# A change to a kernel

A Trainium2 kernel in raw Bass. Each change is traced through the code before it is run; then its result is given, and at the end why.

## The inputs

From the reference program:

~~~python
D_MODEL = 1024
BATCH = 1
SEQ = 128
DEPTH = 2
DEC_BATCH = 1
DEC_SEQ = 512
PAST_LEN = 256
GRID_W = 64
HEAD_DIM = 64
W_A = D_MODEL // 4
W_B = D_MODEL // 2
W_C = D_MODEL - W_A - W_B
H_A = W_A // HEAD_DIM
HD_A = HEAD_DIM
RWKV_DECAY_LORA = 64
RWKV_ICLR_LORA = 64
RWKV_GATE_LORA = 128
DECAY_SCALE = 0.606531
H_B = W_B // HEAD_DIM
DV = HEAD_DIM
DK = HEAD_DIM // 2
ROPE_PAIRS = DK // 4
ROPE_BASE = 10000.0
Q_BLOCK = 128
LRU_BW = HEAD_DIM
LRU_BLOCKS = W_C // LRU_BW
CONV_W = 4
CONV_LEFT = 2
LRU_C = 8.0
PEER_HEADS = 8
PEER_N_KEYS = 128
PEER_TOPK = 16
PEER_DQ = 256
N_EXPERTS = PEER_N_KEYS ** 2
PEER_BLOCK = 128
D_IN = 3 * W_A + 3 * W_B + 2 * W_C
SPLIT_POINTS = (W_A, 2 * W_A, 3 * W_A, 3 * W_A + W_B, 3 * W_A + 2 * W_B, 3 * W_A + 3 * W_B, 3 * W_A + 3 * W_B + W_C)
RMS_EPS = 1e-6
GN_EPS = 64e-5
kernel_name = 'hybrid_diffusion_rwkv7_diffattn_rglru_peer_step'
~~~

The reference program's inputs, by name, type and shape:

~~~text
x_prompt: float32 [1, 128, 1024]
x_sample: float32 [1, 512, 1024]
c: float32 [1, 1024]
cache_k: float32 [1, 2, 8, 256, 64]
cache_v: float32 [1, 2, 8, 256, 64]
state_rwkv: float32 [1, 2, 2, 4, 64, 64]
state_lru: float32 [1, 2, 2, 256]
c_ctx: float32 [1024]
mod_w: float32 [2, 1024, 6144]
mod_b: float32 [2, 6144]
norm1_g: float32 [2, 1024]
norm2_g: float32 [2, 1024]
w_in: float32 [2, 1024, 2816]
w_out: float32 [2, 1024, 1024]
rwkv_w0: float32 [2, 2, 256]
rwkv_wA: float32 [2, 2, 1024, 64]
rwkv_wB: float32 [2, 2, 64, 256]
rwkv_a0: float32 [2, 2, 256]
rwkv_aA: float32 [2, 2, 1024, 64]
rwkv_aB: float32 [2, 2, 64, 256]
rwkv_gA: float32 [2, 1024, 128]
rwkv_gB: float32 [2, 128, 256]
rwkv_kk: float32 [2, 256]
rwkv_ka: float32 [2, 256]
rwkv_rk: float32 [2, 4, 64]
rwkv_ln_g: float32 [2, 256]
diff_lq1: float32 [2, 32]
diff_lk1: float32 [2, 32]
diff_lq2: float32 [2, 32]
diff_lk2: float32 [2, 32]
diff_subln_g: float32 [2, 64]
lru_conv_w: float32 [2, 4, 256]
lru_conv_b: float32 [2, 256]
lru_wa: float32 [2, 2, 4, 64, 64]
lru_ba: float32 [2, 2, 256]
lru_wx: float32 [2, 2, 4, 64, 64]
lru_bx: float32 [2, 2, 256]
lru_lambda: float32 [2, 2, 256]
peer_wq: float32 [2, 1024, 2048]
peer_keys: float32 [2, 8, 2, 128, 128]
peer_u: float32 [2, 16384, 1024]
peer_v: float32 [2, 16384, 1024]
final_norm_g: float32 [1024]
~~~

## The kernel

This version passes the check below. Parts that the changes do not touch are left out, as marked.

~~~python
import itertools
from contextlib import ExitStack
import numpy as np
import concourse.bass as bass
from concourse import mybir
F32 = mybir.dt.float32
U32 = mybir.dt.uint32
F32R = mybir.dt.float32r
BF16 = mybir.dt.bfloat16
F16 = mybir.dt.float16
ALU = mybir.AluOpType
ACT = mybir.ActivationFunctionType
AX = mybir.AxisListType
P = 128
D = 1024
DEPTH = 2
NS = 512
NPR = 128
NT = NS + NPR
TILES = NT // P
PAST = 256
GRID_W = 64
KC = D // P
HD = 64
CA = 2
HA = 4
HB = 8
CB = 4
DK = 32
CC = 2
DECAY_SCALE = 0.606531
CH = 64
PH = 8
TOPK = 16
NKEY = 128
# ... lines 36 to 40 left out
R0, K0, V0, Q0, B0, X0, G0, LW, LA, LG = 0, 2, 4, 6, 10, 14, 16, 18, 19, 20
NPROJ = 21
BH0, KH0 = X0, LW
VTOK = 768
CI = {}
# ... lines 46 to 51 left out
VI = {}
# ... lines 53 to 61 left out
        self.eng, self.sem, self.n = eng, sem, 0
# ... lines 63 to 74 left out
        self.nc, self.ctx, self.dram = nc, ctx, dram
        self.sems = []
        self.n = 0
    def sem(self, name):
        s = self.phase.enter_context(self.nc.semaphore(name))
        self.sems.append(s)
        return s
# ... lines 82 to 88 left out
            def _(pool):
                for x in self.gathers:
                    pool.dma_reset(range(x.num, x.num + 1))
                for a in runs:
                    b = a
                    while b in nums:
                        b += 1
                    pool.sem_clear(range(a, b))
        self.phase.close()
    def sb(self, st, name, shape, dt=F32):
        self.n += 1
        return st.enter_context(self.nc.sbuf_tensor(f"{name}_{self.n}", shape, dt))
# ... lines 101 to 153 left out
        self.ring, self.rows = places
# ... lines 155 to 215 left out
        def _(sync):
            sync.dma_start(g.keep[:, :], d["consts"][:, 0:NKEEP]).then_inc(loaded, 16)
            sync.dma_start(cond[:, :, :], d["cond"]).then_inc(loaded, 16)
            mod.load(sync, range(1))
            sync.dma_start(g.xT[:, :, :], d["x"]).then_inc(x_in, 16)
            mod.load(sync, range(1, DEPTH * NEARLY))
            load_ahead(g, sync, arrived, d["vecs"][0], lambda n: d["w_proj"][0, n])
            sync.wait_ge(arrived, 16 * (W_RING + 1))
        @block.vector
        def _(ve):
            ve.memset(g.scond[:, :, :], 0.0).then_inc(padded, 1)
            ve.memset(g.rms_eps, RMS_EPS)
            for i, eps in enumerate((SUB_EPS, GN_EPS)):
                ve.memset(g.eps[:, i:i + 1], eps)
            ve.wait_ge(loaded, 32)
            ve.tensor_reduce(g.groups[:, :], g.ident.rearrange("p (j m) -> p m j", m=MG)[:, 0:2, :], AX.X, ALU.add).then_inc(grouped, 1)
        @block.scalar
        def _(act):
            act.wait_ge(loaded, 32)
            act.wait_ge(padded, 1)
            nc.scalar.activation(g.scond[:, :, 0:2], cond[:, :, :], ACT.Silu).then_inc(silu, 1)
            for i in range(DEPTH * NEARLY + 1):
                mod.on_scalar(act, i)
                if i == 0:
                    act.wait_ge(x_in, 16)
                    nc.scalar.preload_act_table_set(LOG_EXP)
                    for kc in range(KC):
                        ahead.square(act, kc)
            ahead.root(act)
        @block.tensor
        def _(pe):
            pe.wait_ge(silu, 1)
            pe.wait_ge(grouped, 1)
            for i in range(DEPTH * NEARLY + 1):
                mod.on_tensor(pe, i)
                if i >= 1:
                    ahead.sum(pe, i - 1)
def mod_shifts(g, c, products, first, n, norm):
    v, ve = g.v, c.eng
# ... lines 255 to 258 left out
    i, name, part = norm
# ... lines 260 to 274 left out
        for bank, (a, b) in enumerate(((0, NS), (NS, NT))):
# ... lines 276 to 282 left out
def norm_programs(g, st, name, out, gain, shift, squares, low=None, kept=None, roots=None, chunks=None, ahead=False):
# ... lines 284 to 289 left out
    raw = (lambda kc: out[:, kc, :]) if low is None else (lambda kc: t[:, kc % 3, :]) if kept is None else (lambda kc: kept[:, kc, :])
# ... lines 291 to 316 left out
    def vector(ve, then=lambda kc: None):
# ... lines 318 to 334 left out
PROJ_RING = 3
W_RING = 4
VP = 2 * P
ROPE = 8
class Recurrence:
# ... lines 340 to 366 left out
    def convolve(self, ve, k, c):
# ... lines 368 to 370 left out
        for j in (0, 1, 3):
            for a, b in self.SEQS:
                to, of = (slice(a + 2 - j, b), slice(a, b - 2 + j)) if j < 2 else (slice(a, b - 1), slice(a + 1, b))
# ... lines 374 to 423 left out
        before = [x for x in range(4) if self.GATE_COLUMN[x] + 1 <= self.GATE_COLUMN[u] + (2 if root else 1)]
# ... lines 425 to 463 left out
def proj_stage(g, l, wb, gb):
    nc, d, R, W = g.nc, g.dram, PROJ_RING, W_RING
    NV = VTOK // VP
    w_in = [g.sem(f"proj_w_loaded{i}") for i in range(W)]
# ... lines 468 to 474 stand in the diff
                             lambda kc, c: g.modT[:, kc, c:c + 1], None, low=g.h2[1], ahead=True,
                             chunks=tmp[:, :, :, :].rearrange("p a b n -> p (a b n)")[:, 0:3 * NT].rearrange("p (s n) -> p s n", n=NT))
        raw = g.first_w
        hi = g.sb(st, "proj_hi", [P, W, KC, P], F32R)
        lo = g.sb(st, "proj_lo", [P, W, KC, P], F32R)
        cs = g.sb(st, "ropecs", [P, 2, NS])
# ... lines 481 to 483 left out
        def value_slots(i):
            pair = sorted((NPROJ + 2 * i + j) % W for j in range(2))
            return pair, slice(pair[0], pair[1] + 1, pair[1] - pair[0])
        def weights(n):
# ... lines 488 to 490 left out
            at = i * VP + value_slots(i)[0].index(n % W) * P
            return d["w_v"][l, :, :, at:at + P]
        def slot_free(eng, n):
            if n >= NPROJ + W:
                eng.wait_ge(vt_ready, TILES * ((n - W - NPROJ) // 2 + 1))
            elif n >= W:
                eng.wait_ge(ready, n - W + 1)
        NW = NPROJ + 2 * NV
        @block.gpsimd
        def _(pool):
            lru.zero_weights(pool)
            pool.wait_ge(loaded, 32)
            pool.wait_ge(taken, NPROJ)
            for c in range(ROPE):
                if c >= 2:
                    pool.wait_ge(added, c - 1)
                pool.tensor_tensor(tmp[:, 0, c % 2, :], g.proj[:, Q0 + c, 0:NS], cs[:, 0, :], ALU.mult).then_inc(cosd, 1)
        @block.sync
        def _(sync):
            lru.load(sync)
            at = CI["cos"][0]
            sync.dma_start(cs[:, :, :], d["consts"][:, at:at + 2 * NS]).then_inc(loaded, 16)
            sync.dma_start(perm[:, :], d["consts"][:, CI["perm"][0]:CI["perm"][0] + P]).then_inc(loaded, 16)
# ... lines 514 to 523 stand in the diff
                if n >= W:
                    act.wait_ge(w_in[n % W], 16 * (n // W))
                slot_free(act, n)
                nc.scalar.activation(hi[:, n % W, :, :], raw[:, n % W, :, :], ACT.Copy).then_inc(w_hi, 1)
            high(0)
            norm["scalar"](act, lambda kc: high(kc + 1) if kc + 1 < R else None)
            high(R)
            vectors.exps(act)
            for n in range(NPROJ):
                lru.on_scalar(act, n, taken, vectors)
                high(n + W)
            for n in range(NPROJ + W, NW):
                high(n)
            act.wait_ge(taken, NPROJ)
            nc.scalar.activation(g.proj[:, LW, :], g.proj[:, LW, :], ACT.Tanh)
            nc.scalar.activation(g.proj[:, LG, :], g.proj[:, LG, :], ACT.Sigmoid)
        @block.tensor
        def _(pe):
# ... lines 542 to 563 left out
            def rotate(c):
# ... lines 565 to 569 left out
                pe.matmul(g.ps[:, 2 * R + c % 2, :], perm[:, :], g.proj[:, Q0 + c, 0:NS], start=True, stop=True).then_inc(rot, 1)
            for i in range(NV):
                pe.wait_ge(w_lo, NPROJ + 2 * i + 2)
                at = value_slots(i)[1]
                for t in range(TILES):
                    n = i * TILES + t
                    bank = n % (2 * R)
                    if n < 2 * R:
                        pe.wait_ge(taken, NPROJ - R + bank // 2 + 1)
# ... lines 579 to 588 left out
        def _(ve):
            k = Counter(ve, steps)
            def low(n):
                ve.wait_ge(w_hi, n + 1)
                ve.tensor_tensor(lo[:, n % W, :, :], raw[:, n % W, :, :], hi[:, n % W, :, :].bitcast(F32), ALU.subtract).then_inc(w_lo, 1)
# ... lines 594 to 628 left out
        for bank, (a, b) in enumerate(((0, NS), (NS, NT))):
# ... lines 630 to 632 left out
def rwkv_prepare(g, l, keep, mod, wb, gb):
    nc, d, v = g.nc, g.dram, g.v
    ar, gt, pc = keep
# ... lines 636 to 638 left out
    moved, caches, out_done = g.sem("lru_moved"), g.sem("caches_loaded"), g.sem("cache_stored")
    with ExitStack() as st, nc.Block() as block:
# ... lines 641 to 643 left out
        e = g.outT[:, 0:CA + CB, :].rearrange("p (i j) n -> p i j n", i=2)
        sc = g.sb(st, "scan", [P, 2, NT])
        spare = [ar[:, 1, c, :, :, :].rearrange("p t a n -> p (t a n)") for c in range(CA)]
        squares, norms = [x[:, 0:NT] for x in spare], [x[:, NT:2 * NT] for x in spare]
        @block.sync
# ... lines 649 to 655 stand in the diff
            sync.dma_start(d["new_k"][l], g.proj[:, B0:B0 + CB, NS:NT]).then_inc(out_done, 16)
            sync.wait_ge(caches, 32)
            sync.wait_ge(out_done, 32)
        @block.tensor
        def _(pe):
            n = 0
            def sums(lhs, rhs):
                nonlocal n
                if n >= 10:
                    pe.wait_ge(kk_tk, n - 9)
                elif n >= 2:
                    pe.wait_ge(z_tk, n - 1)
                for bank, (x, y) in enumerate(((0, NS), (NS, NT))):
                    mm = pe.matmul(g.ps[:, 2 * (n % 2) + bank, 0:y - x], lhs, rhs[:, x:y], start=True, stop=True)
                mm.then_inc(zs, 1)
                n += 1
            for q in range(2):
                for dr in range(2):
                    rows = slice(dr * HD, (dr + 1) * HD)
                    for c in range(CA):
                        sums(wb[rows, q, c * P:(c + 1) * P], g.proj[rows, LW if q == 0 else LA, :])
            for c in range(CA):
                pe.wait_ge(sq, c + 1)
                sums(g.bones, squares[c])
            for c in range(CA):
                sums(gb[:, c * P:(c + 1) * P], g.proj[:, LG, :])
            for i in range(MODS_FIRST + 1):
                mod.on_tensor(pe, i)
        @block.scalar
        def _(act):
            for c in range(CC):
                nc.scalar.activation(g.outT[:, CA + CB + c, :], g.proj[:, G0 + c, :], ACT.Copy).then_inc(moved, 1)
# ... lines 688 to 709 left out
            for c in range(CA):
                n = 10 + c
                act.wait_ge(zs, n + 1)
                nc.scalar.activation(gt[:, c, :], g.flat[:, 1024 * (n % 2):1024 * (n % 2) + NT], ACT.Copy).then_inc(z_tk, 1)
# ... lines 714 to 721 left out
        def _(ve):
# ... lines 723 to 726 left out
            def log_sums(i):
# ... lines 728 to 735 left out
                ve.tensor_tensor(e[:, i % 2, 1, :], e[:, i % 2, 0, :], lw[:, i, :], ALU.subtract).then_inc(logs, 1)
# ... lines 737 to 786 left out
HOPS = ["pairs", "lower", "square1", "square2", "square3", "square4", "square5", "inverse",
        "rhs0", "sa0", "state0", "rhs1", "sa1", "state1"]
# ... lines 789 to 796 stand in the diff
    return sum(key_halves(i) for i in range(u)) + half + 1
def is_unit(u):
# ... lines 799 to 810 stand in the diff
    s_ready, m_ready, e_done, r_ready, scaled = (
        g.sem(x) for x in ("scores_ready", "row_max_ready", "exps_ready", "weights_ready", "second_scaled"))
    comb, t_ready = g.sem("probs_combined"), g.sem("probs_transposed")
    pt_ready, o_ready, o_taken = g.sem("probsT_ready"), g.sem("attn_out_ready"), g.sem("attn_out_taken")
    A, B, C, W, S = 0, 1, 2, 3, 4
    OUT = CA * P
    with ExitStack() as st, nc.Block() as block:
        mask = g.sb(st, "mask", [P, 2, 2 * CH])
        low = g.sb(st, "low", [P, 3, CH])
# ... lines 820 to 830 left out
        p = g.sb(st, "p", [P, 2, 2, 2, KH])
        pd = g.sb(st, "pd", [P, 2, 2 * KH])
# ... lines 833 to 838 stand in the diff
        def half(i, dr):
            return i if dr == 0 else 1 - i
        pair_sums = g.ps[:, A:B + 1, :].rearrange("p d (h a n) -> p d h a n", h=HA, a=2)
        by_unit = lambda bank: g.ps[:, bank, :].rearrange("p (u n) -> p u n", n=CH)
        half_bank = lambda bank, upper: g.ps[:, bank, OUT * upper:OUT * (upper + 1)].rearrange("p (c n) -> p c n", c=CA)
        def scores_of(u, c):
            b = S + 2 * c
            return g.ps[:, b:b + 2, 0:KH] if key_halves(u) == 2 else g.ps[:, b:b + 1, 0:P]
        def probs_of(u, c):
            return p[:, u % 2, c, :, :] if key_halves(u) == 2 else p[:, u % 2, c, 0:1, 0:P]
        def flat_probs(u, c):
            whole = p[:, u % 2, c, :, :].rearrange("p k n -> p (k n)")
# ... lines 851 to 864 stand in the diff
                sync.dma_start(d["new_rwkv"][l, h], sz[rows, :, :, h * HD:(h + 1) * HD]).then_inc(stored, 16)
        @block.tensor
        def _(pe):
            def bh(dr, c, t):
                return g.proj[:, BH0 + 2 * dr + c, t * P:(t + 1) * P]
# ... lines 870 to 878 left out
            def turn_keys(dr, t):
                for i, src in enumerate((bh, kh)):
                    for c in range(CA):
                        mm = pe.transpose(g.ps[:, (C, B)[dr], (2 * i + c) * P:(2 * i + c + 1) * P], src(dr, c, t), g.ident)
# ... lines 883 to 889 stand in the diff
                    for dr in range(2):
                        for c in range(CA):
                            for f in blocks:
                                for h in range(2):
                                    rows, at = slice(h * HD, (h + 1) * HD), (2 * dr + c) * 2 * CH
# ... lines 895 to 897 left out
                elif name == "lower":
                    for dr in range(2):
                        for c in range(CA):
                            for f in blocks:
                                for h in range(2):
                                    rows, at = slice(h * HD, (h + 1) * HD), (2 * dr + c) * CH
# ... lines 904 to 908 left out
                elif name.startswith("square") or name == "inverse":
# ... lines 910 to 928 left out
                    if name in XWITH:
                        for u in range(2 * HA):
                            for f in blocks:
                                at = u % HA * 2 * CH
# ... lines 933 to 941 left out
                    if name == "inverse":
                        for dr, c, h, rows in units:
                            col = c * P + h * HD
                            for i, f in enumerate(blocks):
                                at = half(i, dr) * CA * P + col
                                mm = pe.matmul(g.ps[f, B, at:at + HD], mk[f, dr, c, h, 0, :], g.vtok[f, ts[dr], col:col + HD], start=True, stop=True)
                        mm.then_inc(tok_ready, 1)
                else:
# ... lines 950 to 956 left out
                    elif name.startswith("sa"):
                        for c in range(CA):
                            for h in range(2):
                                at = c * P + h * HD
# ... lines 961 to 964 left out
                    else:
                        for c in range(CA):
                            to = [OUT + c * P + half(i, dr) * CH for dr in range(2)]
# ... lines 968 to 970 left out
                            for j in range(2):
                                for h in range(2):
                                    for dr in range(2):
                                        rows, at = slice(h * HD, (h + 1) * HD), c * P + h * HD
# ... lines 975 to 984 left out
            def scores(u):
# ... lines 986 to 988 left out
                rows = [slice((h % 2) * HD + c * DK, (h % 2) * HD + (c + 1) * DK) for c in range(2)]
                q = [g.proj[r, Q0 + h // 2, t * P:(t + 1) * P] for r in rows]
                keys = lambda r, a, b: g.proj[r, B0 + h // 2, a:b]
                if t == TILES - 1:
# ... lines 993 to 1004 stand in the diff
                if half_count(u, k) >= 2:
                    pe.wait_ge(pt_ready, half_count(u, k) - 1)
                if u >= 2:
                    pe.wait_ge(o_taken, u // 2)
                keys = half_keys(u, k)
                for j in range((keys.stop - keys.start) // P):
                    at = keys.start + j * P
# ... lines 1012 to 1032 left out
            for slot, (step, name) in enumerate(SLOTS):
                if slot:
                    pe.wait_ge(byv, slot)
# ... lines 1036 to 1040 left out
                if name in ("rhs0", "rhs1", "sa0", "sa1"):
                    fill(C)
                elif name == "state0":
# ... lines 1044 to 1050 stand in the diff
                else:
                    u, fresh = (2 * pair - 3, 2 * pair) if third == 0 else (2 * pair - 2, 2 * pair + 1)
                    if is_unit(u):
                        turn(u, 0)
                    if is_unit(fresh):
# ... lines 1056 to 1059 left out
        def _(act):
# ... lines 1061 to 1066 left out
            def scale_second(u):
                act.wait_ge(r_ready, u + 1)
                nc.scalar.activation(flat_probs(u, 1), flat_probs(u, 1), ACT.Copy, scale=sm[:, u % 2, 3:4]).then_inc(scaled, 1)
            def take_turned(u, k):
                keys = half_keys(u, k)
# ... lines 1072 to 1074 left out
                nc.scalar.activation(pt[:, u % 2, keys], g.ps[:, W, 0:keys.stop - keys.start], ACT.Copy).then_inc(pt_ready, 1)
            def take_keys(n):
                act.wait_ge(bt_ready, n)
                nc.scalar.activation(bt[:, (n - 1) % 2, :, :].rearrange("p i n -> p (i n)"), g.ps[:, (B, C)[n % 2], :], ACT.Copy).then_inc(bt_taken, 1)
            def take(slot, step, name):
                if name.startswith("square"):
                    act.wait_ge(ready, slot + 1)
                    n = int(name[6:])
                    if n == 1:
                        nc.scalar.activation(pw, by_unit(A), ACT.Copy).then_inc(bya, 1)
                        take_keys(2 * step + 2)
                    else:
                        nc.scalar.activation(pwt[:, (n + 1) % 2, :, :], by_unit(C), ACT.Copy).then_inc(bya, 1)
                elif name == "lower":
                    take_keys(2 * step + 1)
# ... lines 1090 to 1098 stand in the diff
                else:
                    u, fresh = (2 * pair - 3, 2 * pair) if third == 0 else (2 * pair - 2, 2 * pair + 1)
                    for k in both_halves(u):
                        take_turned(u, k)
                    if third == 0 and is_unit(fresh - 1):
                        scale_second(fresh - 1)
# ... lines 1105 to 1110 stand in the diff
            def masked(dst, dr, src):
                return ve.tensor_tensor(dst, src, mask[:, dr, :].unsqueeze(1).broadcast_to([P, CA, 2 * CH]), ALU.mult)
            def keys_masked(dr, h, bank, upper):
                return masked(mk[:, dr, :, h, :, :].rearrange("p c a n -> p c (a n)"), dr, half_bank(bank, upper))
# ... lines 1115 to 1171 left out
            def row_max(u, c):
                ve.wait_ge(s_ready, u + 1)
# ... lines 1174 to 1185 left out
            def out(u):
                h, t = UNITS[u]
                ve.wait_ge(o_ready, u // 2 + 1)
                ve.tensor_copy(g.outT[:, CA + h // 2, t * P:(t + 1) * P], g.ps[:, W, KH:KH + P]).then_inc(o_taken, 1)
# ... lines 1190 to 1193 left out
            for slot, (step, name) in enumerate(SLOTS):
                ve.wait_ge(ready, slot + 1)
                nx += name in XSUMS
                take(step, name, nx).then_inc(xsum if name in XWITH else byv, 1)
# ... lines 1198 to 1204 stand in the diff
                    if is_unit(2 * pair - 1):
                        weights(2 * pair - 1)
                elif third == 1:
                    if is_unit(2 * pair):
                        weights(2 * pair)
                    if is_unit(2 * pair - 1):
                        combine(2 * pair - 1)
                    if is_unit(2 * pair - 3):
                        out(2 * pair - 3)
# ... lines 1214 to 1225 stand in the diff
    roots, rec_roots, bonus, bonus_tk, scaled, rec_done, steps = (
        g.sem(f"tail_{x}") for x in ("roots", "rec_roots", "bonus_in", "bonus_taken", "scaled", "rec_done", "steps"))
    high, low = g.sem("out_high"), g.sem("out_low")
# ... lines 1229 to 1232 left out
    with ExitStack() as st, nc.Block() as block:
        out2 = [g.sb(st, f"out{x}", [P, KC, NT], F32R) for x in ("hi", "lo")]
        hi = g.sb(st, "wout_hi", [P, W, KC, P], F32R)
        lo = g.sb(st, "wout_lo", [P, W, KC, P], F32R)
        raw = g.sb(st, "wout_raw", [P, R, KC, P])
# ... lines 1238 to 1243 left out
        pair = lambda n: 6 - 2 * (n % 2)
        flat = lambda n: g.flat[:, 512 * pair(n):512 * pair(n) + NT]
        @block.sync
        def _(sync):
            def load(n):
                if n >= R:
                    sync.wait_ge(w_lo, n - R + 1)
                sync.dma_start(raw[:, n % R, :, :], d["w_out"][l, n]).then_inc(w_in[n % R], 16)
            for n in range(R):
                load(n)
            mod.load(sync, range(1))
            for n in range(R, 2 * R):
                load(n)
            mod.load(sync, range(1, 2))
            for n in range(2 * R, KC):
                load(n)
            mod.load(sync, range(2, mod.n))
            sync.wait_ge(states_stored, 32)
        @block.tensor
        def _(pe):
# ... lines 1264 to 1276 left out
            for c in range(CA):
                pe.wait_ge(rec_sq, c + 1)
                pe.wait_ge(logs, CB - CA + c + 1)
                sum_heads(REC + c, s[:, CB + c, :])
            for c in range(CA):
                pe.wait_ge(bonus, c + 1)
                pe.wait_ge(logs, CB + c + 1)
# ... lines 1284 to 1288 left out
            pe.wait_ge(w_lo, S - 1)
# ... lines 1290 to 1316 left out
        def _(act):
# ... lines 1318 to 1353 left out
            act.wait_ge(states_stored, 32)
# ... lines 1355 to 1368 left out
        def _(ve):
            k = Counter(ve, steps)
            def w_low(n):
                ve.wait_ge(w_hi, n + 1)
                ve.tensor_tensor(lo[:, n % W, :, :], raw[:, n % R, :, :], hi[:, n % W, :, :].bitcast(F32), ALU.subtract).then_inc(w_lo, 1)
            def out_low(p):
                kc = CHUNKS[p]
                ve.wait_ge(high, p + 1)
                ve.tensor_tensor(out2[1][:, kc, :], g.outT[:, kc, :], out2[0][:, kc, :].bitcast(F32), ALU.subtract).then_inc(low, 1)
# ... lines 1378 to 1381 left out
            for c in range(CA):
                ve.wait_ge(sums, c + 1)
                ve.scalar_tensor_tensor(g.outT[:, c, :], flat(c), -1.0 / HD, g.outT[:, c, :], ALU.mult, ALU.add).then_inc(centred, 1)
# ... lines 1385 to 1394 left out
            for c in range(CA):
                ve.wait_ge(sums, BONUS + c + 1)
                ve.tensor_tensor(bo[:, c, :], flat(BONUS + c), g.proj[:, V0 + c, :], ALU.mult).then_inc(bonus_tk, 1)
# ... lines 1398 to 1413 left out
            for c in range(CA):
                ve.tensor_tensor(g.outT[:, c, :], g.outT[:, c, :], gt[:, c, :], ALU.mult).then_inc(rec_done, 1)
            for c in range(CA):
# ... lines 1417 to 1422 stand in the diff
                if n + W < KC:
                    w_low(n + W)
# ... lines 1425 to 1438 left out
U_RING = 4
SPARSE = 2
ND = NT - SPARSE * P
ORDER = [TILES - 1, TILES - 2, *range(TILES - SPARSE)]
class HiddenAhead:
# ... lines 1444 to 1450 left out
    def load(self, sync, n, slot, first=False):
        if not first:
            sync.wait_ge(self.h_ready, n - U_RING + 1)
        sync.dma_start(self.u[:, slot, :, :], self.g.dram["peer_u"][self.l, n]).then_inc(self.u_in[slot], 16)
# ... lines 1455 to 1466 left out
    def gelu_to_spill(self, act, n, slot, times, first=False):
        if not first:
            act.wait_ge(self.spilled[slot], times * 16)
        self.gelu(act, n, slot).then_inc(self.h_taken, 1)
    def spill(self, sync, n, slot):
        sync.wait_ge(self.h_taken, n + 1)
        sync.dma_start(self.g.dram["hidden"][:, bass.ds(n, 1), :], self.hh[:, slot, :].unsqueeze(1)).then_inc(self.spilled[slot], 16)
class Gathered:
    def __init__(self, g, st):
        self.rows = [g.sb(st, "rows", [P, P], U32) for _ in range(SPARSE)]
# ... lines 1477 to 1484 left out
        rows = bass.IndirectOffsetOnAxis(self.rows[x][:, slot:slot + 1], 0)
# ... lines 1486 to 1488 left out
Q_RING = 4
# ... lines 1490 to 1517 left out
def select_stage(g, l, h, v16, i16, sel, hid, own):
# ... lines 1519 to 1529 left out
    TOKENS, TURNED, SUMS, SCORES = 2, 4, 5, 7
# ... lines 1531 to 1537 left out
    with ExitStack() as st, nc.Block() as block:
        norm = norm_programs(g, st, "norm2", h, lambda kc, c: g.gain[:, 1, kc, c:c + 1],
                             lambda kc, c: g.modT[:, 3 * KC + kc, c:c + 1], h, roots=sel[:, 0:2, :])
        raw = g.sb(st, "query_raw", [P, Q_RING, KC, P])
# ... lines 1542 to 1544 left out
        s2 = g.sb(st, "s2", [P, 2, TILES - 1, NKEY])
# ... lines 1546 to 1552 left out
        hi = g.sb(st, "hi", [P, 2, PH, TOPK], U32)
# ... lines 1554 to 1560 left out
        def _(sync):
            def load_w(i):
                if i >= Q_RING:
                    sync.wait_ge(ready, i - Q_RING + 1)
                sync.dma_start(raw[:, i % Q_RING, :, :], d["peer_wq"][l, i % NC]).then_inc(w_in[i % Q_RING], 16)
            for i in range(Q_RING):
                load_w(i)
            sync.dma_start(kt[:, :, :], d["peer_keys"][l]).then_inc(keys_loaded, 16)
            for u in range(U_RING):
                hid.load(sync, u, u, first=True)
            for what, i in order:
                if what == "column" and i + Q_RING < 2 * NC:
                    load_w(i + Q_RING)
                elif what == "block":
                    hid.load(sync, i + U_RING, i % U_RING)
                    hid.spill(sync, i, i % 2)
        @block.gpsimd
        def _(pool):
            for m in range(DOTS_AHEAD):
                x, slot = divmod(m, P)
                if slot == 0:
                    pool.wait_ge(listed, x + 1)
                if m >= SELECT_RING:
                    pool.wait_ge(used, m - SELECT_RING + 1)
                own.gather(pool, d["peer_u_rows"], x, slot, ring[:, m % SELECT_RING, :]).then_inc(row_in[m % SELECT_RING], 16)
# ... lines 1586 to 1830 left out
DOTS = SPARSE * P - DOTS_AHEAD
ROWS = DOTS + SPARSE * P
PER_TURN = ROWS * GB // NKEY
LEAD = 13
EARLY = 3
# ... lines 1836 to 1972 left out
        def _(sync):
            def tile(t, q, i, last):
                if not (last and q >= 2):
                    hid.load(sync, t + (N0 + U_RING), q)
                hid.spill(sync, t + N0, q % 2)
                if last and q == U_RING - 1:
                    sync.wait_ge(hid.h_ready, AHEAD - 1)
                    for b in range(2):
                        sync.wait_ge(hid.spilled[b], 16)
                        head.load_spilled(sync, 0, b)
                sync.wait_ge(taken, t * NO + (NO + 1))
                sync.dma_start(d["gates"][:, 1:, bass.ds(t, 1), :],
                               stage[:, q % 2, GB:, :].rearrange("p (g b) n -> p g (b n)", b=GB).unsqueeze(2)).then_inc(store[q % 2], 16)
            for j in range(2):
                head.load_v(sync, 0, j)
            turns(sync, tile)
        @block.gpsimd
        def _(pool):
            for m in range(RING):
                head.gather(pool, m)
def experts_stage(g, l, hid, gates_stored, own, sel, head):
# ... lines 1994 to 2004 left out
    with ExitStack() as st, nc.Block() as block:
        gw = first_gates(sel)
        x2 = [g.sb(st, f"x{x}", [P, KC, ND], F32R) for x in ("hi", "lo")]
        w2 = [g.sb(st, f"w{x}", [P, GB, ND], F32R) for x in ("hi", "lo")]
        v2 = [g.sb(st, f"v{x}", [P, GB, D], F32R) for x in ("hi", "lo")]
        u2 = [g.sb(st, f"u{x}", [P, 2, KC, P], F32R) for x in ("hi", "lo")]
# ... lines 2011 to 2017 left out
        def _(pool):
            for m in range(RING, ROWS):
                pool.wait_ge(used, m - RING + 1)
                head.gather(pool, m)
# ... lines 2022 to 2089 left out
        def _(act):
# ... lines 2091 to 2132 left out
            at = (DOTS - EARLY) // PER_TURN + 1
# ... lines 2134 to 2140 left out
        def _(ve):
# ... lines 2142 to 2168 left out
            def row(m):
                x, slot = row_of(m)
# ... lines 2171 to 2183 left out
            def turn(i, last):
                at = iter(range(EARLY + i * PER_TURN if i else EARLY, min(EARLY + (i + 1) * PER_TURN, ROWS)))
# ... lines 2186 to 2236 left out
FOLD_RING = 3
def fold_stage(g, l, acc):
# ... lines 2239 to 2242 left out
    with ExitStack() as st, nc.Block() as block:
# ... lines 2244 to 2246 left out
        def _(sync):
            load_ahead(g, sync, arrived, g.dram["vecs_next"][l], lambda n: g.dram["w_next"][l, n])
            sync.wait_ge(arrived, 16 * (W_RING + 1))
# ... lines 2250 to 2252 left out
        def _(act):
            for t in range(dense - 1):
                nc.scalar.activation(y[:, t, :], g.flat[:, 1024 * (t + 1):1024 * (t + 2)], ACT.Copy).then_inc(moved, 1)
            nc.scalar.preload_act_table_set(LOG_EXP)
            for kc in range(KC):
                act.wait_ge(folded, kc + 1)
                ahead.square(act, kc)
            ahead.root(act)
        @block.tensor
        def _(pe):
            for kc in range(KC):
                bank = 2 * (kc % FOLD_RING)
                if kc == 1:
                    pe.wait_ge(moved, 1)
                if kc >= FOLD_RING:
                    pe.wait_ge(folded, kc - FOLD_RING + 1)
                for t in (TILES - 1, TILES - 2):
                    pe.transpose(g.ps[:, bank + t // 4, t % 4 * P:t % 4 * P + P], source(t, kc), g.ident)
                if kc == 0:
                    pe.wait_ge(moved, dense - 1)
                    pe.wait_ge(moved_too, 1)
                for t in range(dense):
                    mm = pe.transpose(g.ps[:, bank, t * P:(t + 1) * P], source(t, kc), g.ident)
                mm.then_inc(tr, 1)
                if kc >= 2:
                    ahead.sum(pe, kc - 2)
            for kc in range(KC - 2, KC):
                ahead.sum(pe, kc)
        @block.vector
        def _(ve):
            t = dense - 1
            ve.tensor_copy(y[:, t, :], g.flat[:, 1024 * (t + 1):1024 * (t + 2)]).then_inc(moved_too, 1)
            for kc in range(KC):
                ve.wait_ge(tr, kc + 1)
                bank = 2 * (kc % FOLD_RING)
                for c, (a, b) in enumerate(((0, NS), (NS, NT))):
                    x = g.xT[:, kc, a:b]
                    i = ve.scalar_tensor_tensor(x, g.ps[:, bank + c, 0:b - a], g.modT[:, 5 * KC + kc, c:c + 1], x, ALU.mult, ALU.add)
                i.then_inc(folded, 1)
def build(nc, dram):
    ctx = ExitStack()
    with ctx:
# ... lines 2295 to 2303 stand in the diff
        g.scond = g.sb(ctx, "scond", [P, KC, MG])
        g.groups = g.sb(ctx, "groups", [P, 2])
        g.tiny = g.sb(ctx, "tiny", [P, 8 + DK])
# ... lines 2307 to 2319 left out
        with nc.Fori(0, DEPTH) as l:
            g.begin()
            with ExitStack() as s1:
                g.proj = g.sb(s1, "proj", [P, NPROJ + 1, NT])
                g.vtok = g.sb(s1, "vtok", [P, TILES, VTOK])
                wb, gb = g.sb(s1, "wB", [P, 2, CA * P]), g.sb(s1, "gB", [P, CA * P])
                with ExitStack() as s2:
                    g.h2 = [g.sb(s2, f"h{x}", [P, KC, NT], F32R) for x in ("hi", "lo")]
                    proj_stage(g, l, wb, gb)
# ... lines 2329 to 2342 stand in the diff
                h = g.sb(s1, "h", [P, KC, NT])
                hid = HiddenAhead(g, s1, l, h)
# ... lines 2345 to 2357 left out
        with ExitStack() as s1:
# ... lines 2359 to 2362 left out
                def _(act):
                    final["scalar"](act)
                block.vector(final["vector"])
            with nc.Block() as block:
                @block.sync
                def _(sync):
                    sync.dma_start(dram["y"], out[:, :, :]).then_inc(y_out, 16)
                    sync.wait_ge(y_out, 16)
def constants():
# ... lines 2372 to 2383 left out
    pair = (i % DK) // 2
    n = np.arange(NT)
    parts = {
# ... lines 2387 to 2394 left out
def kernel(**inputs):
# ... lines 2396 to 2452 left out
    dram = {k: nc.dram_tensor(k, a.shape, F32, kind="ExternalInput").ap() for k, a in arrays.items()}
    outs = {
        "y": (P, KC, NT), "new_k": (L, P, CB, NPR), "new_v": (L, P, 512),
        "new_rwkv": (L, 2, HD, 2, CA, HD), "new_lru": (L, P, 2, CC),
    }
# ... lines 2458 to 2463 stand in the diff
    y = r["y"].transpose(2, 1, 0).reshape(NT, D)
    return (
        y[None, NS:], y[None, :NS],
        r["new_k"].transpose(0, 2, 1, 3).reshape(L, HB, HD, NPR).transpose(0, 1, 3, 2)[None],
        r["new_v"].reshape(L, NPR, HB, HD).transpose(0, 2, 1, 3)[None],
# ... lines 2469 to 2471 left out
~~~

## The check

Each version is built for the chip and then run in the instruction-level simulator with its race detector on. The run must end, and the outputs must be finite and agree with the reference within bounds. A version can fail by a data race, a semaphore race, a deadlock, NaN or inf, wrong values, a read of memory that it has not written, or a refusal by the build. The simulator fills memory that was never written with NaN and refuses most reads of bytes that still belong to an earlier tile.

## Change 1, to the kernel above

~~~diff
--- before.py
+++ after.py
@@ -468,7 +468,7 @@
     w_hi, w_lo, ready, taken, steps = (g.sem(f"proj_{x}") for x in ("w_high", "w_low", "sums_ready", "sums_taken", "lru_steps"))
     vt_ready, vt_taken = g.sem("vtok_ready"), g.sem("vtok_taken")
     loaded, rot, cosd, sind, added = (g.sem(f"rope_{x}") for x in ("consts_loaded", "rotated", "cos_done", "sin_done", "added"))
-    lora_in = g.sem("rwkv_lora_loaded")
+    lora_in, x_out = g.sem("rwkv_lora_loaded"), g.sem("x_put_by")
     with ExitStack() as st, nc.Block() as block:
         tmp = g.sb(st, "ropetmp", [P, 2, 2, NS])
         norm = norm_programs(g, st, "norm1", g.h2[0], lambda kc, c: g.gain[:, 0, kc, c:c + 1],
@@ -514,10 +514,13 @@
             for n in range(W, NW):
                 sync.wait_ge(w_lo, n - W + 1)
                 sync.dma_start(raw[:, n % W, :, :], weights(n)).then_inc(w_in[n % W], 16)
+                if n == 2 * W:
+                    sync.dma_start(d["x_by"], g.xT[:, :, :]).then_inc(x_out, 16)
             sync.dma_start(wb[:, :, :], d["rwkv_B"][l]).then_inc(lora_in, 16)
             sync.dma_start(gb[:, :], d["rwkv_gB"][l]).then_inc(lora_in, 16)
             lru.store(sync)
             sync.wait_ge(lora_in, 32)
+            sync.wait_ge(x_out, 16)
         @block.scalar
         def _(act):
             def high(n):
@@ -649,7 +652,7 @@
         def _(sync):
             sync.dma_start(sc[:, :, :], d["consts"][:, CI["scanF"][0]:CI["scanF"][0] + 2 * NT]).then_inc(loaded, 16)
             mod.load(sync, range(2))
-            sync.dma_start(g.kctx[:, :, :], d["cache_k"][l]).then_inc(caches, 16)
+            sync.dma_start(g.kctx[:, 0, :], d["cache_k"][l, :, 0, :]).then_inc(caches, 16)
             sync.dma_start(g.vctx[:, :, :], d["cache_v"][l]).then_inc(caches, 16)
             mod.load(sync, range(2, MODS_FIRST))
             sync.dma_start(d["new_v"][l], g.vtok[:, TILES - 1, 256:VTOK]).then_inc(out_done, 16)
@@ -789,8 +792,14 @@
 XWITH = ("square2", "square3", "square4")
 XSUMS = (*XWITH, "square5")
 SLOTS = [(step, name) for step in range(TILES) for name in HOPS]
-UNITS = [(h, t) for t in range(TILES) for h in range(HB)]
+UNITS = [(2 * c + j, t) for c in range(CB) for t in range(TILES) for j in range(2)]
+PER_CHUNK = 2 * TILES
 KH = 3 * P
+KEYS = NS + PAST
+LAG = 3
+SPLIT_AT = 3
+Q_PARTS, K_PARTS = (0, 1, 0, 1), (0, 0, 1, 1)
+STACK_DMAS = len(Q_PARTS) * 4 * 3
 def key_halves(u):
     return 2 if UNITS[u][1] < TILES - 1 else 1
 def half_count(u, half):
@@ -799,12 +808,14 @@
     return 0 <= u < len(UNITS)
 def both_halves(u):
     return range(key_halves(u)) if is_unit(u) else ()
-assert len(SLOTS) >= 3 * (len(UNITS) // 2 + 2)
+assert len(SLOTS) >= LAG + 3 * (len(UNITS) // 2 + 2)
 def mix_stage(g, l, keep):
     nc, d = g.nc, g.dram
     ar, gt, pc = keep
     ready, byv, bya, xready, xsum = (g.sem(x) for x in ("products_ready", "by_vector", "by_scalar", "inverse_products", "inverse_sums"))
     loaded, zeroed, stored, own, final = (g.sem(f"scan_{x}") for x in ("loaded", "zeroed", "stored", "steps", "final_states"))
+    key_in, high, low_done, stacked = (g.sem(f"stack_{x}") for x in ("cached_keys_loaded", "high", "low", "landed"))
+    x_back = g.sem("x_loaded_back")
     state_in = g.sem("scan_state_loaded")
     bt_ready, bt_taken, tok_ready, tok_taken = (
         g.sem(x) for x in ("keys_turned", "turned_keys_taken", "token_products", "token_products_taken"))
@@ -833,6 +844,7 @@
         pt = g.sb(st, "pt", [P, 2, 2 * KH])
         mx = g.sb(st, "mx", [P, 2, 2])
         sm = g.sb(st, "sm", [P, 2, 4])
+        q_stack, k_stack = g.q_stack, g.k_stack
         blocks = [slice(f * CH, (f + 1) * CH) for f in range(2)]
         def tile(step, dr):
             return TILES - 1 if step == TILES - 1 else (step if dr == 0 else NS // P - 1 - step)
@@ -851,14 +863,44 @@
             return whole if key_halves(u) == 2 else whole[:, 0:P]
         def half_keys(u, k):
             return slice(k * KH, (k + 1) * KH) if key_halves(u) == 2 else slice(0, P)
+        def raw_parts(c):
+            return g.proj[:, Q0 + c, 0:NS], g.proj[:, B0 + c, 0:NS], g.kctx[:, c % 2, :]
+        def high_parts(c):
+            q, k = (g.outT[:, CA + 2, 0:NS], g.outT[:, CA + 3, 0:NS]) if c == 0 else raw_parts(c - 1)[0:2]
+            return q, k, g.kctx[:, (c + 1) % 2, :]
+        @block.gpsimd
+        def _(pool):
+            for c in range(CB):
+                for n, (raw, hi) in enumerate(zip(raw_parts(c), high_parts(c))):
+                    pool.wait_ge(high, 3 * c + n + 1)
+                    pool.tensor_tensor(raw.bitcast(F32R), raw, hi, ALU.subtract).then_inc(low_done, 1)
         @block.sync
         def _(sync):
+            def stack(c):
+                parts = tuple(zip(high_parts(c), raw_parts(c)))
+                for n in range(3):
+                    sync.wait_ge(low_done, 3 * c + n + 1)
+                    if c and n == 0:
+                        sync.wait_ge(s_ready, c * PER_CHUNK - 2)
+                    for u in range(4):
+                        rows = slice(u * DK, (u + 1) * DK)
+                        for b, part in enumerate(Q_PARTS if n == 0 else K_PARTS):
+                            to = slice(b * DK, (b + 1) * DK)
+                            dst = (q_stack[to, u, :], k_stack[to, u, 0:NS], k_stack[to, u, NS:KEYS])[n]
+                            sync.dma_start(dst.bitcast(F32), parts[n][part][rows, :]).then_inc(stacked, 16)
             sync.dma_start(mask[:, :, :], d["consts"][:, CI["maskF"][0]:CI["maskF"][0] + 4 * CH]).then_inc(loaded, 16)
             sync.dma_start(low[:, :, :], d["consts"][:, CI["lowF"][0]:CI["lowF"][0] + 3 * CH]).then_inc(loaded, 16)
             sync.wait_ge(zeroed, 1)
             for h in range(2):
                 rows = slice(h * HD, (h + 1) * HD)
                 sync.dma_start(sz[rows, :, :, h * HD:(h + 1) * HD], d["state_rwkv"][l, h]).then_inc(state_in, 16)
+            for c in range(CB):
+                stack(c)
+                if c + 1 < CB:
+                    sync.wait_ge(stacked, 16 * STACK_DMAS * (c + 1))
+                    sync.dma_start(g.kctx[:, (c + 1) % 2, :], d["cache_k"][l, :, c + 1, :]).then_inc(key_in, 16)
+            sync.wait_ge(s_ready, CB * PER_CHUNK - 2)
+            sync.dma_start(g.xT[:, :, :], d["x_by"]).then_inc(x_back, 16)
             sync.wait_ge(final, 1)
             for h in range(2):
                 rows = slice(h * HD, (h + 1) * HD)
@@ -883,7 +925,7 @@
                 mm.then_inc(bt_ready, 1)
             units = [(dr, c, h, slice(h * HD, (h + 1) * HD)) for dr in range(2) for c in range(CA) for h in range(2)]
             def fill(bank):
-                pe.matmul(g.ps[:, bank, 0:CA * P], g.ident, g.proj[:, Q0, 0:CA * P], start=True, stop=True)
+                pe.matmul(g.ps[:, bank, 0:CA * P], g.ident, g.proj[:, R0, 0:CA * P], start=True, stop=True)
             def hop(name, step, added):
                 ts = [tile(step, dr) for dr in range(2)]
                 if name == "pairs":
@@ -993,12 +1035,11 @@
                     for c, r in enumerate(rows):
                         mm = pe.matmul(g.ps[:, S + 2 * c, 0:P], q[c], keys(r, NS, NT), start=True, stop=True)
                 else:
-                    for c, r in enumerate(rows):
-                        pe.matmul(g.ps[:, S + 2 * c, 0:KH], q[c], keys(r, 0, KH), start=True, stop=True)
-                    for c, r in enumerate(rows):
-                        pe.matmul(g.ps[:, S + 2 * c + 1, 0:NS - KH], q[c], keys(r, KH, NS), start=True, stop=True)
-                    for c, r in enumerate(rows):
-                        mm = pe.matmul(g.ps[:, S + 2 * c + 1, NS - KH:KH], q[c], g.kctx[r, h // 2, :], start=True, stop=True)
+                    pe.wait_ge(stacked, 16 * STACK_DMAS * (h // 2 + 1))
+                    for c in range(2):
+                        for k in range(2):
+                            mm = pe.matmul(g.ps[:, S + 2 * c + k, 0:KH], q_stack[:, 2 * (h % 2) + c, t * P:(t + 1) * P],
+                                           k_stack[:, 2 * (h % 2) + c, k * KH:(k + 1) * KH], start=True, stop=True)
                 mm.then_inc(s_ready, 1)
             def turn(u, k):
                 pe.wait_ge(comb, u + 1)
@@ -1044,7 +1085,7 @@
                     fill(A)
                 nx += name in XSUMS
                 na += name.startswith("square")
-                pair, third = divmod(slot, 3)
+                pair, third = divmod(slot - LAG, 3)
                 if third == 1:
                     if is_unit(2 * pair - 3):
                         values(2 * pair - 3)
@@ -1090,9 +1131,16 @@
                 elif name == "inverse":
                     act.wait_ge(tok_ready, step + 1)
                     nc.scalar.activation(tv[:, :, :], g.ps[:, B, :].rearrange("p (i n) -> p i n", i=2), ACT.Copy).then_inc(tok_taken, 1)
+            def split_high(c):
+                if c:
+                    act.wait_ge(stacked, 16 * STACK_DMAS * c)
+                    act.wait_ge(key_in, 16 * c)
+                for raw, hi in zip(raw_parts(c), high_parts(c)):
+                    nc.scalar.activation(hi.bitcast(F32R), raw, ACT.Copy).then_inc(high, 1)
+            split_high(0)
             for slot, (step, name) in enumerate(SLOTS):
                 take(slot, step, name)
-                pair, third = divmod(slot, 3)
+                pair, third = divmod(slot - LAG, 3)
                 if third == 1:
                     if is_unit(2 * pair):
                         scale_second(2 * pair)
@@ -1105,6 +1153,8 @@
                     if is_unit(fresh):
                         for c in range(2):
                             exps(fresh, c)
+                        if fresh % PER_CHUNK == SPLIT_AT and fresh // PER_CHUNK + 1 < CB:
+                            split_high(fresh // PER_CHUNK + 1)
         @block.vector
         def _(ve):
             o = Counter(ve, own)
@@ -1198,7 +1248,7 @@
                 if step == TILES - 1 and name == "state1":
                     ve.wait_ge(byv, slot + 1)
                     ve.sem_inc(final, 1)
-                pair, third = divmod(slot, 3)
+                pair, third = divmod(slot - LAG, 3)
                 if third == 0:
                     if is_unit(2 * pair - 2):
                         combine(2 * pair - 2)
@@ -1214,12 +1264,12 @@
                 if third != 1 and is_unit(2 * pair + third // 2):
                     for c in range(2):
                         row_max(2 * pair + third // 2, c)
-    return stored
+    return stored, x_back
 TAIL_RING = 4
 TAIL_RAW = 3
 TAIL_SUMS = 3
 CHUNKS = [CA + CB, CA + CB + 1, *range(CA, CA + CB), *range(CA)]
-def tail_stage(g, l, gt, states_stored):
+def tail_stage(g, l, gt, states_stored, x_back):
     nc, d, v = g.nc, g.dram, g.v
     W, R, S = TAIL_RING, TAIL_RAW, TAIL_SUMS
     sq, rec_sq, sums, centred, logs = (g.sem(f"tail_{x}") for x in ("squared", "rec_squared", "summed", "centred", "logs"))
@@ -1417,6 +1467,7 @@
                 out_low(CC + CB + c)
             w_low(S)
             take = residual_take(g, 2)
+            ve.wait_ge(x_back, 16)
             for n in range(KC):
                 ve.wait_ge(ready, n + 1)
                 take(ve, n, g.ps[:, 2 * (n % S):2 * (n % S) + 2, 0:H2]).then_inc(taken, 1)
@@ -2295,9 +2346,13 @@
         g = Program(nc, ctx, dram)
         g.ps = ctx.enter_context(nc.psum_tensor("ps", [P, 8, 512], F32))
         g.flat = g.ps[:, :, :].rearrange("p b n -> p (b n)")
+        at = (nc.sbuf_base + 31) // 32 * 32
         g.xT = g.sb(ctx, "xT", [P, KC, NT])
+        g.k_stack = nc.alloc_sbuf_tensor_at("k_stack", [P, 4, KEYS], F32R, offset=at)
+        g.q_stack = nc.alloc_sbuf_tensor_at("q_stack", [P, 4, NS], F32R, offset=at + 4 * KEYS * 4)
         g.keep = g.sb(ctx, "keep", [P, NKEEP])
         size = W_RING * KC * P * 4
+        at = (nc.sbuf_usable_end - size) // 32 * 32
         g.first_w = nc.alloc_sbuf_tensor_at("first_w", [P, W_RING, KC, P], F32, offset=(nc.sbuf_usable_end - size) // 32 * 32)
         g.ident, g.ones, g.bones, g.iota = (g.keep[:, i * P:(i + 1) * P] for i in range(4))
         g.vec = g.sb(ctx, "vec", [P, NVEC])
@@ -2329,14 +2384,14 @@
                 g.outT = g.sb(s1, "outT", [P, KC, NT])
                 gt = g.sb(s1, "gt", [P, CA, NT])
                 with ExitStack() as s2:
-                    g.kctx = g.sb(s2, "kctx", [P, CB, PAST])
+                    g.kctx = g.sb(s2, "kctx", [P, 2, PAST])
                     g.vctx = g.sb(s2, "vctx", [P, PAST // P, 512])
                     keep = (g.sb(s2, "ar", [P, 2, CA, TILES, 2, P]), gt, g.sb(s2, "pc", [P, 2, CA, NT // CH]))
                     with ExitStack() as s3:
                         mod = Modulation(g, s3, lambda i: dram["mod_late"][l, i], g.modL, MODS_FIRST, 4)
                         rwkv_prepare(g, l, keep, mod, wb, gb)
-                    states_stored = mix_stage(g, l, keep)
-                tail_stage(g, l, gt, states_stored)
+                    states_stored, x_back = mix_stage(g, l, keep)
+                tail_stage(g, l, gt, states_stored, x_back)
             g.end()
             g.begin()
             with ExitStack() as s1:
@@ -2458,6 +2513,7 @@
     for k, s in outs.items():
         dram[k] = nc.dram_tensor(k, s, F32, kind="ExternalOutput").ap()
     dram["gates"] = nc.dram_tensor("gates", (P, NG, TG, GB * GT_N), F32, kind="Internal").ap()
+    dram["x_by"] = nc.dram_tensor("x_by", (P, KC, NT), F32, kind="Internal").ap()
     dram["hidden"] = nc.dram_tensor("hidden", (P, AHEAD, ND), F32, kind="Internal").ap()
     build(nc, dram)
     r = run_bass_kernel_spmd(nc, [arrays], core_ids=[0]).results[0]
~~~

### Trace

1. Hunks in order.
- `proj_stage`: semaphore `x_out`; at `n == 2 * W` a store of `g.xT` to DRAM `x_by`, with a wait at the end of the sync program.
- `rwkv_prepare`: only chunk 0 of the cached keys goes into `kctx[:, 0, :]`.
- Constants: `UNITS` reordered to (chunk, tile, head of chunk), `LAG`, `STACK_DMAS`; assert changed.
- `mix_stage`: semaphores `key_in`, `high`, `low_done`, `stacked`, `x_back`; a Pool program; `stack(c)` DMAs; cached-key loads; reload of xT; `fill` reads R0; scores read the stacks; slots lag by 3; ACT runs `split_high`.
- Tail: Vector waits for `x_back`.
- `build`: `k_stack` and `q_stack` laid on xT; `kctx` shrinks to two chunks. DRAM tensor `x_by` is declared before `build(nc, dram)` is called.

2. Does the overlay fit xT? xT takes 8·640·4 = 20480 bytes per partition. `k_stack` is 4·768·4 = 12288 and `q_stack` 4·512·4 = 8192, together 20480. `at` is taken just before xT is allocated, rounded to 32. The fit is exact, so `keep` is not reached as long as xT starts at that rounded base; the allocator's code is not printed. The second `at =` is unused. `kctx` loses 2 KiB, so space does not grow.

3. Is x saved before it is overwritten? NW = 21 + 6 = 27 and 2W = 8 lies in `range(4, 27)`, so exactly one store is issued. `sync.wait_ge(x_out, 16)` ends the sync program, and the same queue issues every stack DMA later, so the store has landed. The Trainium skill's DMA page makes the full 16 the landing guarantee. Printed users of xT between there and the tail: none. The reload follows `sync.wait_ge(s_ready, CB * PER_CHUNK - 2)`, value 38; the tail reads x after `ve.wait_ge(x_back, 16)`, put before the `take` loop. The layer's `x_by` read thus ends before the next layer writes it.

4. Does unit order hold? There are 40 units, 10 per chunk: u = 0..7 are tiles 0..3, u = 8, 9 the tile 4 pair. Units 2m and 2m+1 share chunk and tile, as `out` needs, since it writes all 128 rows of `CA + h // 2`. Single-half units now stand in the middle; `half_count` sums `key_halves`, so `turn`'s `pt_ready` count remains right: unit 8 starts after 16 halves, unit 10 after 18. The waits at the head of `scores` and inside `values` are left out.

5. Does the lag go wrong at its ends? Slots 0..2 give pair −1; units −5..−1 all fail `is_unit`, and `both_halves` guards too. Last: `out(39)` needs pair 21, third 1, slot 3 + 63 + 1 = 67, below 70. The assert is 70 >= 3 + 66 = 69, true.

6. Split and stack of chunk 0. ACT writes high parts to outT chunks 4 and 5, columns 0..511, and `kctx[:, 1]`, raising `high` to 1, 2, 3. Pool waits for 1, 2, 3 and puts raw − high in place over raw. Sync waits `low_done` 1, 2, 3 and issues 16 DMAs each, 48 in all, `stacked` to 768. Every operand is SBUF, so Pool is legal. Sources and bitcast destinations are both F32, so no casting DMA on the sync queue. Partition blocks 0..3 times u 0..3 cover all of both stacks, columns 0..511 and 512..767, so no unwritten byte is read.

7. Are the sums right? Blocks pair q (high, low, high, low) with k (high, high, low, low): all four products once. Index `2 * (h % 2) + c` equals the 32-row group `(h % 2) * HD + c * DK` over 32. Keys 384..767 are token keys 384..511, then the cache, the old order. Output is 384 fp32 in one bank, each matmul `start=True`. Both operands are F32R and hold values rounded by ACT or Pool writes. Whether the builder tracks rounding through a DMA is not shown.

8. Chunk reuse, c = 1. Sync waits `stacked` 768 and then loads cached chunk 1 into `kctx[:, 1]`, whose readers were chunk 0's DMAs and Pool, both behind that count. ACT, after `exps` of unit 3, waits 768 and `key_in` 16, then writes high parts to proj Q0, B0 columns 0..511 and `kctx[:, 0]`. Could PE still read those proj columns? Units 8, 9 read columns NS..NT only, and other tiles read stacks. The old `fill` read Q0 columns 0..255, which would have raced; it now reads R0. No printed line of the stage writes R0.

9. Overwriting the stacks. `stack(1)` waits `s_ready` 8, that is, scores 0..7 complete; chunk 2 waits 18, chunk 3 waits 28. Scores 10 waits `stacked` 1536, 30 waits 3072. Can an early count pass from another chunk's DMAs? `stack(1)` is issued only after sync saw 768, and likewise for each next chunk, so each threshold needs all DMAs of its chunks. `key_in` has one load in flight per count, since chunk c + 2's load follows the stack that ACT's split had to feed.

10. Is there a cycle? PE at `scores(10)` needs `stack(1)`: `high` 4..6 from ACT after `exps(3)`, Pool, and `s_ready` 8. Scores 3..9 need nothing from it. ACT may by then wait in `take_turned` for PE, but `split_high(1)` was done at fresh = 3, at least six units earlier. At 13 the split waits 1536, which scores 10 already needed; 23 likewise 2304. Units 33 fails `4 < CB`. Mask, `low` and state loads are issued before the first stack, so the recurrence does not hang behind sync; `final` is waited last.

11. outT chunks 4 and 5 are attention outputs of chunks 2 and 3. The first `out` there belongs to units 20 and 21, after PE waited `stacked` 2304; the chunk 0 reads ended at 768. Ordered.

12. Tail tiles may take the old `kctx` bytes: its loads were waited for through `key_in` 48 and its reads through `stacked` 3072. The semaphore total cannot be formed from the print; six are added, all through `g.sem`.

13. No printed line gives a fault. The riskiest access is the in-place reuse of proj and stacks across chunks, closed by `act.wait_ge(stacked, 16 * STACK_DMAS * c)` and `sync.wait_ge(s_ready, c * PER_CHUNK - 2)`. What remains is the builder's handling of the overlay and of F32R through DMA, and left-out waits on the reordered units. The forecast is a pass.

Verdict before the run: it passes the check (chance of passing: 80 in 100).

### Result

The version passed the check. It also gave the right result on a Trainium2 chip.

## Why change 1 passed

A near version failed with a data race:

~~~text
RaceCondition: Single-core race (core 0)
WRITE(proj_20) without proper synchronization with prior op READ(proj_20) which is PE instruction #1872, but this WRITE is only synchronized with PE instructions through #1863.
Prior Instruction I-3543 :  PE Matmult out=[dt.float32@ps_set+1024:[[4096, 128], [1, 256]]] in=[dt.float32@proj_20_set+3840:[[14080, 128], [1, 256]], dt.float32@keep_2_set:[[512, 128], [1, 128]]] start_tensor_calc=True stop_tensor_calc=True tile_size=(128, 128) tile_position=(0, 0) 
[cut]
~~~

From that version to this one:

~~~diff
--- before.py
+++ after.py
@@ -926,5 +926,5 @@
             units = [(dr, c, h, slice(h * HD, (h + 1) * HD)) for dr in range(2) for c in range(CA) for h in range(2)]
             def fill(bank):
-                pe.matmul(g.ps[:, bank, 0:CA * P], g.ident, g.proj[:, Q0, 0:CA * P], start=True, stop=True)
+                pe.matmul(g.ps[:, bank, 0:CA * P], g.ident, g.proj[:, R0, 0:CA * P], start=True, stop=True)
             def hop(name, step, added):
                 ts = [tile(step, dr) for dr in range(2)]
~~~

The place most likely to break was the reuse of chunk 0's q bytes. `pool.tensor_tensor(raw.bitcast(F32R), raw, hi, ALU.subtract)` writes them in place, and `split_high(1)` later writes chunk 1's high parts over `raw_parts(0)`.

Score matmuls of tiles 0 to 3 no longer read those columns; they read the stacks. Units of tile 4 read columns NS to NT only. The DMA readers are behind `act.wait_ge(stacked, 16 * STACK_DMAS * c)`, 768 for chunk 1.

ACT's read in `split_high(0)` is ordered by `high`, and Pool's read by `low_done` and that same `stacked` wait. The one printed reader left was `fill`. The near version kept `g.proj[:, Q0, 0:CA * P]`. The message's read at `proj_20_set+3840` with 256 elements is that operand: Q0 is 6 and 6·640 is 3840. Its output at `ps_set+1024` is bank 2, so this is `fill(C)`. The write was ordered only through PE #1863, while the read is #1872. The message as cut does not name the writing instruction; likely it is ACT's `split_high(1)`, though Pool's in-place write covers the same columns.

Reading R0 removes the overlap, since no printed line of the stage writes R0. The deciding rule is the message's: a write must be synchronised with the earlier read. In the kernel before the change `fill` read Q0 safely, because no printed line of that stage wrote Q0.

The trace in hindsight. Step 8 decided it: it found that the old `fill` read Q0 columns 0..255 "which would have raced", and that R0 avoids it; the near version's message shows that read, 256 elements at chunk 6. It named ACT's write; Pool's in-place write to the same columns, in step 6, was not set against `fill`.

The counts recount: 48 DMAs give 768 per chunk, and the `s_ready` waits are 8, 18, 28 and 38.

Step 2 rested on unprinted allocator code, step 7 on unshown builder handling of F32R through a DMA, and steps 4 and 12 on left-out waits or an unformed total. The pass and the right chip result settle these doubts for this version.

To carry over. When a change turns an input buffer into scratch that is rewritten during a stage, list every reader of it, including dummy matmuls such as `fill` whose results do not matter, and check that each is ordered with the new writes or reads other bytes.
